# A change to a kernel

A Trainium2 kernel in Tile. Each change is traced through the code before it is run; then its result is given, and at the end why.

## The inputs

From the reference program:

~~~python
D_MODEL = 1024
BATCH = 1
SEQ = 512
DEPTH = 1
DEC_BATCH = 1
DEC_SEQ = 512
PAST_LEN = 128
PLE_DIM = 256
M_HEADS = 4
M_QK = 128
M_V = 256
M_CHUNK = 64
M_CONV = 5
A_HEADS = 8
A_NOPE = 128
A_ROPE = 64
A_V = 128
Q_LORA = 256
KV_LORA = 256
ROPE_THETA = 10000.0
Q_BLOCK = 128
D_FF = -(-(8 * D_MODEL) // (3 * 256)) * 256
EPS = 1e-6
M_QK_W = 2 * M_HEADS * M_QK
M_V_W = M_HEADS * M_V
M_GATE_W = 4 * M_HEADS
MERGE_W = 2 * D_MODEL
IN_SIZES = (M_QK_W, M_V_W, M_V_W, M_GATE_W, Q_LORA, KV_LORA, A_ROPE, MERGE_W)
IN_W = M_QK_W + 2 * M_V_W + M_GATE_W + Q_LORA + KV_LORA + A_ROPE + MERGE_W
kernel_name = "hybrid_mlstm_mla_encoder"
_drawn_inputs = setup_inputs
def setup_inputs(seed: int = 0) -> dict:
    key = jax.random.key(seed)
    ks = jax.random.split(key, 32)
    def nrm(k, shape, scale):
        return jax.random.normal(k, shape, jnp.float32) * scale
    def gain(k, shape):
        return 1.0 + 0.05 * jax.random.normal(k, shape, jnp.float32)
    i_bias = nrm(ks[10], (DEPTH, 2 * M_HEADS), 0.1)
    f_bias = 3.0 + nrm(ks[11], (DEPTH, 2 * M_HEADS), 0.5)
    return {
        "x_prompt": nrm(ks[0], (BATCH, SEQ, D_MODEL), 1.0),
        "x_sample": nrm(ks[1], (DEC_BATCH, DEC_SEQ, D_MODEL), 1.0),
        "p_prompt": nrm(ks[2], (DEPTH, BATCH, SEQ, PLE_DIM), 1.0),
        "p_sample": nrm(ks[3], (DEPTH, DEC_BATCH, DEC_SEQ, PLE_DIM), 1.0),
        "g_mix": gain(ks[4], (DEPTH, D_MODEL)),
        "w_in": nrm(ks[5], (DEPTH, D_MODEL, IN_W), D_MODEL ** -0.5),
        "b_gate": jnp.concatenate([i_bias, f_bias], axis=-1),
        "conv_w": nrm(ks[6], (DEPTH, M_CONV, M_QK_W), M_CONV ** -0.5),
        "g_mhead": gain(ks[7], (DEPTH, M_V_W)),
        "w_mo": nrm(ks[8], (DEPTH, M_V_W, D_MODEL), M_V_W ** -0.5),
        "g_q": gain(ks[9], (DEPTH, Q_LORA)),
        "w_uq": nrm(ks[12], (DEPTH, Q_LORA, A_HEADS * (A_NOPE + A_ROPE)), Q_LORA ** -0.5),
        "g_kv": gain(ks[13], (DEPTH, KV_LORA)),
        "w_ukv": nrm(ks[14], (DEPTH, KV_LORA, A_HEADS * (A_NOPE + A_V)), KV_LORA ** -0.5),
        "w_ao": nrm(ks[15], (DEPTH, A_HEADS * A_V, D_MODEL), (A_HEADS * A_V) ** -0.5),
        "w_out": nrm(ks[16], (DEPTH, D_MODEL, D_MODEL), D_MODEL ** -0.5),
        "g_ffn": gain(ks[17], (DEPTH, D_MODEL)),
        "w_gate": nrm(ks[18], (DEPTH, D_MODEL, D_FF), D_MODEL ** -0.5),
        "w_up": nrm(ks[19], (DEPTH, D_MODEL, D_FF), D_MODEL ** -0.5),
        "w_down": nrm(ks[20], (DEPTH, D_FF, D_MODEL), D_FF ** -0.5),
        "w_ple": nrm(ks[21], (DEPTH, PLE_DIM, D_MODEL), PLE_DIM ** -0.5),
        "w_ple_gate": nrm(ks[22], (DEPTH, D_MODEL, D_MODEL), D_MODEL ** -0.5),
        "g_final": gain(ks[23], (D_MODEL,)),
    }
def setup_inputs(seed=0):
    import zlib
    import numpy as np
    out = dict(_drawn_inputs(seed))
    spreads = {}
    factors = {'g_mhead': 17.293, 'g_q': 8.0, 'g_kv': 8.0, 'g_ffn': 6.006}
    for name, (base, spread) in spreads.items():
        noise = np.random.default_rng([zlib.crc32(name.encode()), seed]).standard_normal(out[name].shape)
        drawn = base * np.exp(spread * noise) if base else spread * noise
        out[name] = __import__('jax').numpy.asarray(drawn.astype(out[name].dtype))
    for name, factor in factors.items():
        out[name] = (out[name] * factor).astype(out[name].dtype)
    return out
~~~

## The kernel

This version passes the check below. Parts that the changes do not touch are left out, as marked.

~~~python
from contextlib import ExitStack
import concourse.bass as bass
import concourse.tile as tile
from concourse import mybir
from concourse._compat import with_exitstack
F32 = mybir.dt.float32
F32R = mybir.dt.float32r
I32 = mybir.dt.int32
AF = mybir.ActivationFunctionType
ALU = mybir.AluOpType
PSUM = bass.MemoryType.PSUM
DRAM = bass.MemoryType.DRAM
P = 128
T = 512
NB = T // P
G = 2
D = 1024
KD = D // P
# ... lines 19 to 23 left out
NEG = -1.0e30
# ... lines 25 to 30 left out
NCOL = 80
W8 = {}
for _n in ["gate"]:
    W8[_n] = 0
for _h in range(MH):
    for _i, _n in enumerate(["q", "k", "v0", "v1", "o0", "o1"]):
        W8[f"{_n}{_h}" if len(_n) == 1 else f"{_n[0]}{2 * _h + int(_n[1])}"] = 1 + 6 * _h + _i
for _i in range(2):
    W8[f"cq{_i}"] = 25 + _i
    W8[f"ckv{_i}"] = 27 + _i
for _i in range(8):
    W8[f"gm{_i}"] = 29 + _i
    W8[f"ga{_i}"] = 37 + _i
    W8[f"mo{_i}"] = 45 + _i
    W8[f"ao{_i}"] = 53 + _i
    W8[f"out{_i}"] = 61 + _i
    W8[f"pg{_i}"] = 69 + _i
for _i in range(NF):
    W8[f"fg{_i}"] = 77 + _i
    W8[f"fu{_i}"] = 77 + NF + _i
NW8 = 77 + 2 * NF
FWD_OFF = [0, 4, 7, 9]
BWD_OFF = [0, 1, 3, 6]
@with_exitstack
def encoder_kernel(ctx: ExitStack, tc: tile.TileContext, a):
    nc = tc.nc
    pinned = [False]
    class Engine:
        def __init__(self, e):
# ... lines 60 to 72 stand in the diff
    ids = [0]
    def nm(s):
        ids[0] += 1
        return f"{s}_{ids[0]}"
    class Slots:
        def __init__(self, name, side=None, **bufs):
            self.ctx = ExitStack()
            self.pool = self.ctx.enter_context(tc.tile_pool(name=name, bufs=1, side=side, reuse_waits="tile"))
# ... lines 81 to 85 left out
    WP = Slots("WP", wst=2, whi=2, wlo=2)
    EV = Slots("EV", ch=2, bk=2)
# ... lines 88 to 94 left out
            t = self.tags[n]
            return self.pool.tile([P, T], F32, name=nm(n), tag=t, bufs=self.bufs[t])
    pb = [None]
    def banks(name, bufs, **tags):
        if pb[0]:
            pb[0].ctx.close()
        pb[0] = Banks(name, bufs, tags) if name else None
    def bank(n="mm"):
# ... lines 103 to 109 stand in the diff
        return cols[:, o : o + 1]
    one = cp.tile([P, 1], F32, name="one")
    GP.memset(one, 1.0)
    onesr = cp.tile([P, P], F32R, name="onesr")
    GP.tensor_copy(out=onesr, in_=one.to_broadcast([P, P]))
    ones = onesr.bitcast(F32)
    rcol = [cp.tile([P, 2 * NB], F32, name=f"rcol{g}") for g in range(G)]
    hg = cp.tile([P, 8], F32, name="hg")
    V.tensor_scalar(out=hg, in0=cols[:, 24:32], scalar1=0.5, scalar2=None, op0=ALU.mult)
    def lo_of(out, src, hi, e=V):
        e.tensor_tensor(out=out, in0=src, in1=hi.bitcast(F32), op=ALU.subtract)
    def split(src, sl, tag, n, e=V):
        hi = sl(tag, n + "h", F32R)
        S.copy(hi, src)
        lo = sl(tag, n + "l", F32R)
        lo_of(lo, src, hi, e)
        return hi, lo
# ... lines 127 to 133 stand in the diff
        lo_of(lo[:, :n], st[:, :n], hi[:, :n])
        return hi, lo
    last_mm = [None]
    def proj1(w, x, nk=KD, off=0, bn="mm", tok=slice(0, T), mid=None):
        whi, wlo = w
        bk = bank(bn)[:, tok]
        for k in range(nk):
            c = slice(off + k * P, off + (k + 1) * P)
            if mid and k == nk - 3:
                mid()
            hi, lo = (v[:, tok] for v in x[k])
            E.matmul(bk, whi[:, c], hi, start=k == 0, stop=False)
            E.matmul(bk, whi[:, c], lo, start=False, stop=False)
            last_mm[0] = E.matmul(bk, wlo[:, c], hi, start=False, stop=k == nk - 1)
        return bk
    def w8(name):
        return weight(a["w8"][W8[name]])
    def rsqrt(src, n, scale):
# ... lines 152 to 155 left out
        V.tensor_scalar(out=v, in0=src, scalar1=scale, scalar2=EPS, op0=ALU.mult, op1=ALU.add)
        sh = tl("ri", I32)
        V.tensor_scalar(out=sh, in0=v.bitcast(I32), scalar1=1, scalar2=None, op0=ALU.logical_shift_right)
        y0 = tl("ry", I32) if w == 8 else sh
        V.tensor_scalar(out=y0, in0=sh, scalar1=-1, scalar2=MAGIC, op0=ALU.mult, op1=ALU.add)
        y = y0.bitcast(F32)
        t = tl("rt")
        V.tensor_tensor(out=t, in0=y, in1=y, op=ALU.mult)
        V.tensor_tensor(out=t, in0=t, in1=v, op=ALU.mult)
        t2 = tl("ru")
        V.scalar_tensor_tensor(out=t2, in0=t, scalar=-10.0 / 3, in1=t, op0=ALU.add, op1=ALU.mult)
        y1 = tl("rx") if w == 8 else y
        V.scalar_tensor_tensor(out=y1, in0=t2, scalar=5.0, in1=y, op0=ALU.add, op1=ALU.mult)
        t = tl("rt")
        V.tensor_tensor(out=t, in0=y1, in1=y1, op=ALU.mult)
        V.scalar_tensor_tensor(out=t, in0=t, scalar=-27.0 / 1024, in1=v, op0=ALU.mult, op1=ALU.mult)
        y2 = tl("rw") if w == 8 else t2
        V.scalar_tensor_tensor(out=y2, in0=t, scalar=0.5625, in1=y1, op0=ALU.add, op1=ALU.mult)
# ... lines 174 to 181 left out
    def spread(r, diag, b0=0, nb=NB):
        rh = sm.tile([P, 8], F32R, name=nm("rh"), tag="rh", bufs=2)[:, 0 : 2 * nb]
        V.tensor_copy(out=rh, in_=r)
        rl = sm.tile([P, 8], F32, name=nm("rl"), tag="rl", bufs=2)[:, 0 : 2 * nb]
        V.tensor_tensor(out=rl, in0=r, in1=rh.bitcast(F32), op=ALU.subtract)
        bc = bank("rbc")[:, b0 * P : (b0 + nb) * P]
        for i, v in enumerate((rh.bitcast(F32), rl)):
            dg = diag()[:, 0 : nb * P]
            V.tensor_tensor(
                out=dg.rearrange("p (a b) -> p a b", a=nb),
                in0=ident[:, None, :].to_broadcast([P, nb, P]),
# ... lines 193 to 197 left out
    def spread_f32(r, b0=0, nb=NB, bn="rbc"):
        bc = bank(bn)
        for i in range(nb):
            E.matmul(
                bc[:, (b0 + i) * P : (b0 + i + 1) * P], r[:, 2 * i : 2 * i + 1].to_broadcast([P, P]), ident,
# ... lines 203 to 215 left out
        def add(self, src, keep=False, tok=slice(0, T)):
            q = self.sl(self.tag, "sq")
            S.activation(out=q[:, tok], in_=src[:, tok], func=AF.Square)
            if self.sq and not keep:
                V.tensor_tensor(out=self.sq[0][:, tok], in0=self.sq[0][:, tok], in1=q[:, tok], op=ALU.add)
            else:
                self.sq.append(q)
        def rstd_bank(self, n, b0=0, nb=NB):
            return rstd_bank(self.sq, n, self.sl, None, b0, nb)
    def gsplit(src, gcol, sl, tag, n):
        hi = sl(tag, n + "h", F32R)
        S.activation(out=hi, in_=src, func=AF.Copy, scale=gcol)
        lo = sl(tag, n + "l", F32R)
        V.scalar_tensor_tensor(out=lo, in0=src, scalar=gcol, in1=hi.bitcast(F32), op0=ALU.mult, op1=ALU.subtract)
        return hi, lo
    LAT = Slots("LAT", "right", raw=8)
    H = Slots("H", h=32, rs=2)
    MC = Slots("MC", sel=2)
    X0 = Slots("X0", x=16, raw=2, tr=15)
    R = Slots("R", "right", r=12, tr=2)
    h, rs1 = [], []
    xs = [[X0("x", "x") for _ in range(KD)] for _ in range(G)]
    def split_x(g):
        h.append([gsplit(xs[g][k], col("g_mix", k), H, "h", "h") for k in range(KD)])
    def norm_x(g):
        q = xs[g]
        for k in range(KD):
            if k in (2, 5):
                GP.tensor_tensor(out=q[k], in0=q[k], in1=q[k], op=ALU.mult)
            else:
                S.activation(out=q[k], in_=q[k], func=AF.Square)
        for i, j, e in ((2, 5, GP), (0, 1, V), (3, 4, GP), (6, 7, V), (0, 3, V), (2, 6, V), (0, 2, V)):
            e.tensor_tensor(out=q[i], in0=q[i], in1=q[j], op=ALU.add)
        t = H("rs", "rs1")
# ... lines 250 to 259 stand in the diff
        return t
    early = {}
    split_x(0)
# ... lines 263 to 269 stand in the diff
    early["cq0", 1] = raw(proj1(wq, h[1]))
    norm_x(0)
    norm_x(1)
    def hproj(w, g, out, bk=None):
        V.tensor_tensor(out=out, in0=rs1[g], in1=proj1(w, h[g]) if bk is None else bk, op=ALU.mult)
        return out
    gsd = [dr.tile([64, T], F32, name=f"gsd{g}") for g in range(G)]
    rid = [dr.tile([16, T], F32, name=f"rid{i}") for i in range(2)]
    lfd = dr.tile([16, T], F32, name="lfd")
    for g in range(G):
        s = EV("ch", "gsb")
        V.tensor_tensor(out=s, in0=early["gate", g], in1=rs1[g], op=ALU.mult)
        S.activation(out=s, in_=s, func=AF.Identity, bias=col("b_gate"))
# ... lines 283 to 290 stand in the diff
            early[n, g] = raw(proj1(w, h[g]))
    X0.close()
    nmr = MC.pool.tile([P, T], F32R, name="nmr")
    mcols = [MC.pool.tile([P, 5, NB, 2, 4], F32, name=f"mcols{g}") for g in range(G)]
    identr = MC.pool.tile([P, P], F32R, name="identr")
    V.tensor_copy(out=identr, in_=ident)
    aug = MC.pool.tile([P, 2, NB, 2], F32, name="aug")
# ... lines 298 to 308 stand in the diff
    def row(n):
        return R("r", n)[0:64]
# ... lines 311 to 317 stand in the diff
    V.reciprocal(out=z, in_=z)
    V.tensor_tensor(out=z, in0=u, in1=z, op=ALU.mult)
    V.tensor_tensor(out=u, in0=z, in1=z, op=ALU.mult)
    V.tensor_scalar(out=q, in0=u, scalar1=1.0 / 17, scalar2=None, op0=ALU.mult)
    for n in (15, 13, 11, 9, 7, 5, 3):
        V.scalar_tensor_tensor(out=q, in0=q, scalar=1.0 / n, in1=u, op0=ALU.add, op1=ALU.mult)
# ... lines 324 to 336 stand in the diff
    ri = row("ri")
    rf = row("rf")
    flip(rf, rf_n)
    flip(ri, ri_n)
    b = row("b")
    rmask = row("rm")
    GP.memset(rmask, 1.0)
    GP.memset(rmask.rearrange("p (a b) -> p a b", a=NB)[:, :, 0:1], 0.0)
    V.tensor_tensor_scan(out=b, data0=rmask, data1=rf, initial=0.0, op0=ALU.mult, op1=ALU.add)
    A = [row(f"A{d}") for d in range(NB)]
    V.tensor_tensor(out=A[0], in0=ri, in1=b, op=ALU.subtract)
    M = row("M")
    mprev = sm.tile([64, 4], F32, name="mprev")
    GP.memset(mprev, 0.0)
# ... lines 351 to 358 left out
    for d in range(1, NB):
        GP.tensor_copy(out=A[d][:, (NB - d) * P : T], in_=A[0][:, (NB - d) * P : T])
# ... lines 361 to 370 left out
    V.tensor_tensor(out=em, in0=b, in1=M, op=ALU.add)
    S.activation(out=em, in_=em, func=AF.Exp, scale=-1.0)
    V.tensor_scalar(out=M, in0=M, scalar1=-1.0, scalar2=None, op0=ALU.mult)
# ... lines 374 to 376 left out
    V.tensor_tensor(out=nmr[64:128], in0=Mn, in1=nmr[0:64].bitcast(F32), op=ALU.subtract)
    for d in range(NB + 1):
        src = A[d] if d < NB else em
        fl = row("fl")
        flip(fl, src)
        tp = bank("tpc")
        for j in range(NB):
            E.transpose(tp[:, j * 64 : (j + 1) * 64], fl[:, j * P : (j + 1) * P], ident[0:64, 0:64])
        t4 = tp[:, 0 : NB * 64].rearrange("p (a d x) -> p a d x", a=NB, d=2)
        for g in range(G):
            V.tensor_copy(out=mcols[g][:, d], in_=t4[:, :, :, 4 * g : 4 * g + 4])
    M1 = Slots("M1", qk=8, tr=4, to=4, va=4, S=8)
    R.close()
    M2 = Slots("M2", w=1, ph=2, pl=2, hm=2)
    hzd = [[dr.tile([P, T], F32, name=f"hzd{g}_{c}") for c in range(8)] for g in range(G)]
    mst = [None] * MH
    def mlstm_proj(hd):
        qk = [[None, None] for _ in range(G)]
        for qi, nme in enumerate(["q", "k"]):
            w = w8(f"{nme}{hd}")
            ch = 4 * qi + hd
            for g in range(G):
# ... lines 399 to 401 left out
                S.activation(out=acc, in_=bk, func=AF.Copy, scale=cw[2])
# ... lines 403 to 408 left out
                S.activation(out=bk, in_=acc, func=AF.Tanh, scale=0.5)
# ... lines 410 to 412 left out
        wv = [w8(f"v{2 * hd + c}") for c in range(2)]
        for g in range(G):
            v2 = [M1("va", "va", F32R, (P, NB, 258)) for _ in range(2)]
            for i in range(2):
                GP.tensor_copy(out=v2[i][:, :, 256:258], in_=aug[:, i])
            bks = [bank(), bank()]
            for i in range(NB):
                out = bks[i // 2][:, 256 * (i % 2) : 256 * (i % 2) + 256]
                tb = slice(i * P, (i + 1) * P)
                for k in range(KD):
                    whi, wlo = wv[k // 4]
                    n = slice(256 * (k % 4), 256 * (k % 4) + 256)
                    hi, lo = h[g][k]
                    E.matmul(out, hi[:, tb], whi[:, n], start=k == 0, stop=False)
                    E.matmul(out, lo[:, tb], whi[:, n], start=False, stop=False)
                    E.matmul(out, hi[:, tb], wlo[:, n], start=False, stop=k == KD - 1)
            for i in range(NB):
# ... lines 430 to 432 left out
                S.activation(out=hi_, in_=src, func=AF.Copy, scale=sc)
                V.scalar_tensor_tensor(
                    out=lo_, in0=src, scalar=sc, in1=hi_.bitcast(F32), op0=ALU.mult, op1=ALU.subtract
# ... lines 436 to 438 left out
        for g in range(G):
            (qh, ql), (kh, kl) = qk[g]
            st = []
            for j in range(NB):
# ... lines 443 to 447 left out
                s = M1("S", "st")
                S.activation(out=s, in_=bk, func=AF.Copy, scale=0.25 * P**-0.5)
                st.append(s)
            sts.append(st)
        to = [[None] * 2 for _ in range(G)]
        for c in range(2):
            w = w8(f"o{2 * hd + c}")
# ... lines 455 to 460 stand in the diff
        st = sts[g]
        hm = M2("hm", "hm", F32, (P, NB, 256))
        ssq = sm.tile([P, NB], F32, name=nm("ssm"), tag="ssm", bufs=2)
        dn = sm.tile([P, 2 * NB], F32, name=nm("dn"), tag="dn", bufs=2)
        rc = sm.tile([P, 2 * NB], F32, name=nm("rc"), tag="rc", bufs=2)
        for d in range(2):
            sel = MC("sel", "sel", F32R, (P, P))
            rw = 32 * d + 4 * g + hd
            GP.tensor_copy(out=sel, in_=esel[:, rw : rw + 1].to_broadcast([P, P]))
# ... lines 470 to 481 left out
            for j in range(NB):
                blocks = range(j, NB) if d == 0 else range(0, j + 1)
                for n, i in enumerate(blocks):
                    src = b1 if i == j else b0
                    S.activation(
# ... lines 487 to 489 left out
                        bias=mcols[g][:, abs(i - j), j, d, hd : hd + 1],
                    )
                lo_i, hi_i = blocks[0], blocks[-1] + 1
                cc = slice(offs[j] * P, (offs[j] + len(blocks)) * P)
                V.tensor_tensor(out=w[:, cc], in0=w[:, cc], in1=st[j][:, lo_i * P : hi_i * P], op=ALU.mult)
            S.copy(phi, w)
            lo_of(plo, w, phi)
            for i in range(NB):
# ... lines 498 to 515 left out
                if d == 0:
                    S.activation(out=hm[:, i, :], in_=bk[:, 0:256], func=AF.Copy, scale=rc[:, e : e + 1])
# ... lines 518 to 520 left out
                        op0=ALU.mult, op1=ALU.add,
                    )
                    S.activation(out=bk[:, 0:256], in_=hm[:, i, :], func=AF.Square, accum_out=ssq[:, i : i + 1])
        rs = rsqrt(ssq, NB, 1.0 / 256)
        for i in range(NB):
            V.tensor_scalar(out=hm[:, i, :], in0=hm[:, i, :], scalar1=rs[:, i : i + 1], scalar2=None, op0=ALU.mult)
        for c in range(2):
            tp = bank("ht")
# ... lines 529 to 536 stand in the diff
        for j, (n, gn, g) in enumerate(pairs):
            sq = [M1("tr", "sq") for _ in range(2)]
            for i in range(2):
                S.activation(out=sq[i], in_=early[f"{n}{i}", g], func=AF.Square)
            GP.tensor_tensor(out=sq[0], in0=sq[0], in1=sq[1], op=ALU.add)
            sumsq(pc[:, 8 * j : 8 * j + 8], sq[:1])
        ro = sm.tile([P, 32], F32, name="ro")
        for j, (n, gn, g) in enumerate(pairs):
# ... lines 545 to 556 left out
    for hd in range(MH):
        for g in range(G):
            if (hd, g) == LATN:
                lat_norms()
            mlstm_chain(hd, g)
        if hd < MH - 1:
            mlstm_proj(hd + 1)
    tmd = [[dr.tile([P, T], F32, name=f"tmd{g}_{c}") for c in range(KD)] for g in range(G)]
    tad = [[dr.tile([P, T], F32, name=f"tad{g}_{c}") for c in range(KD)] for g in range(G)]
    def merge_gate(name, dst, c):
        w = w8(f"{name}{c}")
# ... lines 568 to 574 stand in the diff
    M2.close()
    M1.close()
    MC.close()
    banks("P2", dict(mm=2, pj=1, sc=2, tp=2, av=1), mm="mm", pj="pj", sc="sc", tp="pt", av="av")
    Q = Slots("Q", tr=3, qkv=12, qst=4, p=3, ph=1, pl=1)
    QL = Slots("QL", lat=16)
    lat = {}
    for n in ("ckv", "cq"):
        lat[n] = [[split(early[f"{n}{i}", g], QL, "lat", n) for i in range(2)] for g in range(G)]
    LAT.close()
    WX = Slots("WX", "right", wst=2, s3=2, wp=1)
    vd = [[dr.tile([NB, P, T], F32, name=f"vd{g}{i}") for i in range(2)] for g in range(G)]
    for half in range(2):
        whi, wlo = weight(a["wv"][half])
        for g in range(G):
            for i in range(NB):
                bk = bank()
                for k in range(2):
                    n = slice(T * k, T * k + T)
                    hi, lo = (x[:, i * P : (i + 1) * P] for x in lat["ckv"][g][k])
                    E.matmul(bk, hi, whi[:, n], start=k == 0, stop=False)
                    E.matmul(bk, lo, whi[:, n], start=False, stop=False)
# ... lines 597 to 608 stand in the diff
        V.tensor_tensor(out=r[0:n], in0=src[0:n], in1=cos[0:n], op=ALU.mult)
        s = Q("tr", "rs")
        for i in range(nblk):
            o = i ^ 1
            V.tensor_tensor(
                out=s[32 * o : 32 * o + 32], in0=src[32 * i : 32 * i + 32], in1=sin[32 * i : 32 * i + 32], op=ALU.mult
            )
        V.tensor_tensor(out=r[0:n], in0=r[0:n], in1=s[0:n], op=ALU.add)
        return r
# ... lines 618 to 624 stand in the diff
        for o in (0, 64):
            S.copy(kh[o : o + 64], r[0:64])
        for o in (0, 64):
            V.tensor_tensor(out=kl[o : o + 64], in0=r[0:64], in1=kh[0:64].bitcast(F32), op=ALU.subtract)
        kst.append((kh, kl))
    scale = (128 + 64) ** -0.5
    qst = [[None] * 2 for _ in range(G)]
    def attn_proj(hd, g, wa):
        if hd % 2 == 0:
            r = rope(proj1(wa, lat["cq"][g], 2, 0, "pj"), 4)
            st0 = Q("qst", "qs0", F32R)
            st1 = Q("qst", "qs1", F32R)
            S.copy(st0[0:64], r[0:64])
            S.copy(st1[64:128], r[64:128])
            V.tensor_tensor(out=st0[64:128], in0=r[0:64], in1=st0[0:64].bitcast(F32), op=ALU.subtract)
            V.tensor_tensor(out=st1[0:64], in0=r[64:128], in1=st1[64:128].bitcast(F32), op=ALU.subtract)
            qst[g] = [st0, st1]
        qn = split(proj1(wa, lat["cq"][g], 2, 256, "pj"), Q, "qkv", "qn")
# ... lines 643 to 649 stand in the diff
        (qh, ql), (nh, nl), (vh, vl), q2 = ops
        kh, kl = kst[g]
        ph = Q("ph", "aph", F32R, (P, NB, T))
        pl = Q("pl", "apl", F32R, (P, NB, T))
        for i in range(NB):
            c = slice(i * P, (i + 1) * P)
            bk = bank("sc")
            E.matmul(bk, qh[:, c], nh, start=True, stop=False)
# ... lines 658 to 663 left out
            V.tensor_scalar(out=mx[:, 1:2], in0=mx[:, 0:1], scalar1=-scale, scalar2=None, op0=ALU.mult)
            p = Q("p", "p")
            S.activation(out=p, in_=bk, func=AF.Exp, bias=mx[:, 1:2], scale=scale, accum_out=mx[:, 2:3])
            V.reciprocal(out=mx[:, 3:4], in_=mx[:, 2:3])
            if i != 1:
                S.activation(out=p, in_=p, func=AF.Copy, scale=mx[:, 3:4])
            else:
                V.tensor_scalar(out=p, in0=p, scalar1=mx[:, 3:4], scalar2=None, op0=ALU.mult)
            tp = bank("pt")
            for j in range(NB):
                E.transpose(tp[:, j * P : (j + 1) * P], p[:, j * P : (j + 1) * P], ident)
            tp3 = tp.rearrange("p (a b) -> p a b", a=NB)
            S.copy(ph[:, :, c], tp3)
            lo_of(pl[:, :, c], tp3, ph[:, :, c])
        ob = bank("av")
        for j in range(NB):
            c = slice(j * P, (j + 1) * P)
            E.matmul(ob, vh[:, c], ph[:, j], start=j == 0, stop=False)
            E.matmul(ob, vl[:, c], ph[:, j], start=False, stop=False)
# ... lines 683 to 692 stand in the diff
    def op(name, n, dt):
        return (H if name in ("P1", "P2", "P7", "P6") else late["OP"])("h", n, dt)
    class Ops:
        def __init__(self, raw, tmp, sums):
            self.raw, self.tmp, self.sums = raw, tmp, sums
            self.r, self.t, self.x = {}, {}, {}
        def get(self, n, k):
            if (n, k) not in self.r:
                self.r[n, k] = self.raw({"a": 0, "b": 1, "c": 0, "d": 1}[n], k + 4 * (n in "cd"))
            return self.r[n, k]
        def part(self, name, k):
            if name in ("P1", "P2", "P3"):
# ... lines 705 to 711 stand in the diff
                add(out=t, in0=t, in1=self.get("a", k), op=ALU.subtract)
            elif name == "P5":
# ... lines 714 to 721 stand in the diff
            for k in ks:
                if len(x) == k:
                    src = self.part(name, k)
                    hi = op(name, "xh", F32R)
                    S.copy(hi, src)
                    lo = op(name, "xl", F32R)
                    lo_of(lo, src, hi)
                    x.append((hi, lo))
# ... lines 730 to 734 left out
    def wsplit(src):
        n, t = src.shape[-1], wpair()
        hi, lo = t[:, 0:n], t[:, n : 2 * n]
        S.copy(hi, src)
        lo_of(lo, src, hi)
        return hi, lo
    class Seven:
        def __init__(self, srcs, kh, ops, out):
            n = kh * P
# ... lines 744 to 753 stand in the diff
                src = a11
            elif name == "P2":
                src = a12
            elif name == "P7":
                src = WX("s3", "s3")[:, :n]
                GP.tensor_tensor(out=src, in0=a11, in1=a21, op=ALU.add)
                GP.tensor_tensor(out=a21, in0=a21, in1=a22, op=ALU.add)
            elif name == "P6":
                GP.tensor_tensor(out=a11, in0=a11, in1=a21, op=ALU.add)
                src = a11
            elif name == "P5":
                src = a21
            elif name == "Q4":
                src = a22
            else:
                GP.tensor_tensor(out=a12, in0=a12, in1=a11, op=ALU.add)
                src = a12
            return wsplit(src)
        def product(self, name):
            whi, wlo = self.weights(name)
            b, first = {"P1": ("b1", 1), "P6": ("b1", 0), "P5": ("b1", 0), "P3": ("b1", 0), "P2": ("b0", 1),
                        "P7": ("b2", 1), "Q4": ("b2", 0)}[name]
            if first:
                self.bk[b] = bank(b)
            bk = self.bk[b]
            sk = dict(skip_group_check=True)
            for k in range(self.kh):
                c = slice(k * P, (k + 1) * P)
                hi, lo = self.ops.x[name][k]
# ... lines 783 to 788 stand in the diff
        if head:
            order = [(0, "P1"), (0, "P2"), (1, "P1"), (1, "P2"), (0, "P7"), (0, "P6"), (0, "P5"), (0, "Q4"), (1, "P7"), (0, "P3")]
        for i in range(1 if head else 0, len(quads)):
            for n in ("P6", "+P1", "P5", "+P2", "Q4", "+P7", "P3"):
                if n[0] != "+":
                    order.append((i, n))
# ... lines 795 to 807 stand in the diff
            if name in ("P1", "P6", "P5"):
                t = late["OP"]("ev", "u")
                S.copy(t, bk["b1"])
                keep[name] = t
            if name in ("P2", "P5", "Q4"):
                t = keep[{"P2": "P1", "P5": "P5", "Q4": "P6"}[name]]
                b = bk["b0" if name == "P2" else "b2"]
                V.tensor_tensor(out=t, in0=b, in1=t, op=ALU.add if name == "P2" else ALU.subtract)
                put({"P2": (0, 0), "P5": (1, 1), "Q4": (1, 0)}[name], t)
            if name == "P3":
                put((0, 1), bk["b1"])
        return out
    evn = [0]
    def ev4(n):
        evn[0] += 1
# ... lines 823 to 836 stand in the diff
        merge_gate(*bulk.pop(0))
    for hd in range(AH):
        if hd < AH - 1:
            wa = weight(a["wa"][hd + 1])
# ... lines 841 to 852 stand in the diff
    Q.close()
    late["OP"] = Slots("OP", h=24, sg=4, ev=8)
    z1d = [[dr.tile([P, T], F32, name=f"z1d{g}_{c}") for c in range(KD)] for g in range(G)]
    yr = [[None] * KD for _ in range(G)]
    banks("PF", dict(b0=2, b1=3, b2=2, sp=1), b0="b0", b1="b1", b2="b2", sp="sp")
    def put_z(c):
        def put(at, t):
# ... lines 860 to 866 stand in the diff
            cc, g = c + 4 * at[0], at[1]
            z = load4(z1d[g][cc])
            y = load(tad[g][cc], late["OP"] if c == 0 else X2, "sg" if c == 0 else "x")
            V.scalar_tensor_tensor(out=y, in0=y, scalar=1.0, in1=t, op0=ALU.add, op1=ALU.mult)
            V.tensor_tensor(out=y, in0=y, in1=z, op=ALU.add)
            yr[g][cc] = y
        return put
    oops = Ops(lambda g, k: load(ozd[g][k], X2, "x"), lambda: late["OP"]("ev", "t"), lambda n: V if n == "P7" else GP)
    def pair(kind, c, ops, put):
        return ops, lambda: Seven([a["w8"][W8[f"{kind}{i}"]] for i in (c, c + 4)], 4, ops, outputs(put))
    chain([pair("mo", c, hops, put_z(c)) for c in range(4)] + [pair("ao", c, oops, put_y(c)) for c in range(4)])
    y = [[None] * KD for _ in range(G)]
    for g in range(G):
        for k in (0, 4, 1, 5, 2, 6, 3, 7):
            t = yr[g][k]
            hi = H("h", "yh", F32R)
            S.activation(out=hi, in_=t, func=AF.Copy, scale=0.5)
            lo = H("h", "yl", F32R)
            V.scalar_tensor_tensor(out=lo, in0=t, scalar=0.5, in1=hi.bitcast(F32), op0=ALU.mult, op1=ALU.subtract)
            y[g][k] = (hi, lo)
    OP = late["OP"]
    banks("P3", dict(mm=5, tp=1, bc=2), mm="mm", tp="ssc", bc="rbc")
# ... lines 889 to 902 left out
        V.scalar_tensor_tensor(out=t, in0=x2[g][k], scalar=col("g_ffn", k), in1=rs2[g], op0=ALU.mult, op1=ALU.mult)
        return t
    h2 = Ops(hn, lambda: OP("ev", "t"), lambda n: GP if n == "Q4" else V)
    def spread2(g):
        rs2[g] = spread_f32(r2[g])
    def out_proj(g, c, mid=None):
        bk = proj1(w8(f"out{c}"), y[g], mid=mid)
        x = load(a[f"x{g}"][c], X2, "x", "x2")
        V.tensor_tensor(out=x, in0=x, in1=bk, op=ALU.add)
# ... lines 912 to 915 left out
    pp, wple = [], []
    for c in range(KD):
        pinned[0] = c == KD - 1
        out_proj(1, c, {0: lambda: sums(0), 1: lambda: spread2(0)}.get(c))
        if c == 0:
            inv(0)
        if 2 <= c < 6:
            h2.need("P1", [c - 2])
            h2.need("P2", [c - 2])
        if c == 3:
            pp = [[split(load(a[f"p{g}"][k], OP, "ev"), OP, "h", "pl") for k in range(2)] for g in range(G)]
# ... lines 927 to 933 stand in the diff
    todo = [(c, g) for c in range(KD) for g in range(G)]
# ... lines 935 to 946 stand in the diff
    inv(1)
    emb(1)
    spread2(1)
    emb(2)
    for k in range(4):
        h2.get("b", k)
        h2.get("d", k)
        emb(1)
        h2.need("P7", [k])
        emb(1)
    emb(len(todo))
    pinned[0] = False
    for n in ("P6", "P3", "P5", "Q4"):
        h2.need(n)
    banks("PF", dict(b0=2, b1=3, b2=2, sp=1), b0="b0", b1="b1", b2="b2", sp="sp")
    actd = {}
    sgn = [0]
    def sg_tile():
        sl_, tag = ((H, "rs"), (OP, "sg"), (EV, "ch"), (OP, "sg"), (EV, "bk"))[sgn[0] % 5]
        sgn[0] += 1
        return sl_(tag, "sg")
    def gate_up(f1, f2):
        sg, ac = {}, {}
        def gate(at, t):
            sg[at] = sg_tile()
            S.activation(out=sg[at], in_=t, func=AF.Silu)
        def up(at, t):
            e = V if at == (0, 1) else GP
            e.tensor_tensor(out=sg[at], in0=sg[at], in1=t, op=ALU.mult)
            ac[at] = sg[at]
            if len(ac) == 4:
                a_, b_, c_, d_ = (ac[x] for x in ((0, 0), (0, 1), (1, 0), (1, 1)))
                t1, t3, t2, t4 = (OP("ev", "t") for _ in range(4))
                GP.tensor_tensor(out=t1, in0=a_, in1=b_, op=ALU.subtract)
                GP.tensor_tensor(out=t3, in0=b_, in1=d_, op=ALU.subtract)
                GP.tensor_tensor(out=t2, in0=t3, in1=a_, op=ALU.subtract)
# ... lines 983 to 989 stand in the diff
    class Loaded:
        def __init__(self, f0, nk):
            self.f0, self.nk, self.x = f0, nk, {}
        def need(self, name):
            if name not in self.x:
                self.x[name] = []
                for j in range(self.nk):
                    src = load(actd[self.f0 + j, name], OP, "ev")
                    hi = op(name, "xh", F32R)
                    S.copy(hi, src)
                    lo = op(name, "xl", F32R)
                    lo_of(lo, src, hi)
                    self.x[name].append((hi, lo))
    def add_to(c1, c2):
        def put(to, b, op=ALU.add):
            V.tensor_tensor(out=to, in0=to, in1=b, op=op)
        def out(name, bk):
            if name == "P1":
                put(x2[0][c1], bk["b1"])
            elif name == "P2":
                put(x2[0][c1], bk["b0"])
            elif name == "P6":
                put(x2[0][c2], bk["b1"], ALU.subtract)
            elif name == "P5":
                put(x2[1][c2], bk["b1"], ALU.subtract)
                put(x2[1][c2], bk["b2"])
            elif name == "Q4":
                put(x2[0][c2], bk["b2"])
            elif name == "P3":
# ... lines 1019 to 1026 left out
    quads, f0 = [], 0
    for nf in FF_PARTS:
        for j in range(nf // 2):
            quads += gate_up(f0 + j, f0 + j + nf // 2)
        f0 += nf
    f0 = 0
    for pi, nf in enumerate(FF_PARTS):
        quads += down(pi, f0, nf // 2)
        f0 += nf
    chain(quads, head=True)
    banks("P4", dict(mm=5, tp=1, bc=2), mm="mm", tp="ssc", bc="rbc")
    x3 = [[None] * KD for _ in range(G)]
    for c in range(KD):
        for g in range(G):
            x3[g][c] = split(x2[g][c], H, "h", "x")
# ... lines 1042 to 1048 stand in the diff
        for k in range(KD):
            if mid and k == 4:
                mid()
            whi, wlo = ws[k // 4]
            c = slice(k % 4 * P, k % 4 * P + P)
            hi, lo = (v[:, tok] for v in x[k])
            E.matmul(bk, whi[:, c], hi, start=k == 0, stop=False)
            E.matmul(bk, whi[:, c], lo, start=False, stop=False)
            E.matmul(bk, wlo[:, c], hi, start=False, stop=k == KD - 1)
        return bk
    def embed(c, g, bk, tok=slice(0, T), bp=None, keep=False):
        bp = load(emd[g][c], OP, "ev") if bp is None else bp
        t, x = sl("h", "pt")[:, tok], x2[g][c][:, tok]
        S.activation(out=t, in_=bk, func=AF.Tanh, scale=0.5)
        V.scalar_tensor_tensor(out=t, in0=t, scalar=1.0, in1=bp[:, tok], op0=ALU.add, op1=ALU.mult)
        V.scalar_tensor_tensor(out=x, in0=t, scalar=0.5, in1=x, op0=ALU.mult, op1=ALU.add)
        ss[g].add(x2[g][c], keep, tok)
    def finish(g, cs, b0=0, nb=NB):
        tok, n = slice(b0 * P, (b0 + nb) * P), nb * P
        per = T // n
        for c0 in range(cs[0], cs[-1] + 1, per):
            ob = sl("h", "o")
            for i in range(per):
                c = c0 + i
                V.scalar_tensor_tensor(
# ... lines 1074 to 1080 stand in the diff
    def spread3(g, b0=0, nb=NB):
        rs2[g] = spread_f32(r2[g], b0, nb)
    for c in range(LEAD):
        w = halves(c)
        for g in range(G):
            embed(c, g, proj2(w, x3[g]))
    for c in range(LEAD, KD):
        embed(c, 0, proj2(halves(c), x3[0]))
    w = halves(LEAD)
    pinned[0] = True
# ... lines 1091 to 1093 left out
        bk = proj2(w, x3[1], mid=(lambda: sums(0)) if s == 0 else (lambda: spread3(0)) if s == 1 else None)
# ... lines 1095 to 1103 left out
    bps = [load(emd[1][c], OP, "ev") for c in range(KD - 2, KD)]
    toks = [slice(0, T // 2), slice(T // 2, T)]
    H0 = NB // 2
    bk = [proj2(ws[0], x3[1], toks[0])]
# ... lines 1108 to 1128 left out
    rs2[1] = rs_
    finish(1, list(range(KD)), H0, H0)
    pinned[0] = False
    OP.close()
    H.close()
    EV.close()
    WP.close()
    X2.close()
# ... lines 1137 to 1142 stand in the diff
    import numpy as np
    f = np.float32
    i = {k: np.asarray(v) for k, v in inputs.items()}
    def chunked(w):
        k, n = w.shape
        return np.ascontiguousarray(w.reshape(k // P, P, n // P, P).transpose(2, 1, 0, 3)).reshape(n // P, P, k)
    def tr(x):
        return np.ascontiguousarray(x.T).reshape(-1, P, T)
# ... lines 1151 to 1157 left out
    for hd in range(MH):
# ... lines 1159 to 1162 left out
    w8 = chunked(np.concatenate(cols_, axis=1))
    for hd in range(MH):
        v = w_in[:, 1024 + 256 * hd : 1024 + 256 * hd + 256].reshape(2, 4, P, 256)
        w8[W8[f"v{2 * hd}"] : W8[f"v{2 * hd}"] + 2] = v.transpose(0, 2, 1, 3).reshape(2, P, D)
    assert w8.shape == (NW8, P, D), w8.shape
# ... lines 1168 to 1174 left out
    for hd in range(AH):
# ... lines 1176 to 1178 left out
    wple = chunked(i["w_ple"][0]).reshape(2, 4, P, 256).transpose(0, 2, 1, 3).reshape(2, P, 1024)
# ... lines 1180 to 1183 left out
    cols = np.zeros((P, NCOL), f)
    def put(name, v):
        o, n = COLS[name]
        cols[:, o : o + n] = v
    for n in ("g_mix", "g_ffn", "g_final", "g_mhead", "g_q", "g_kv"):
        put(n, i[n].reshape(-1, P).T)
    cols[64:72, COLS["b_gate"][0]] = i["b_gate"][0][0:8]
    cols[96:104, COLS["b_gate"][0]] = i["b_gate"][0][8:16]
# ... lines 1192 to 1194 left out
    cos, sin = np.cos(ang).astype(f), np.sin(ang).astype(f)
    s, t = np.meshgrid(ar(P), ar(P), indexing="ij")
    mask = np.stack([np.where(t < s, f(NEG), f(0)), np.where(t > s, f(NEG), f(0))])
    esel = (ar(P)[:, None] % 64 == ar(64)[None, :]).astype(f)
    d = dict(
        x0=tr(i["x_prompt"][0]), x1=tr(i["x_sample"][0]), p0=tr(i["p_prompt"][0, 0]), p1=tr(i["p_sample"][0, 0]),
        w8=w8, wa=wa, wv=wv, wple=wple, cols=cols, ident=np.eye(P, dtype=f),
        cos=np.concatenate([cos] * 4), sin=np.concatenate([sin, -sin] * 2),
        mask=mask, esel=esel,
# ... lines 1204 to 1220 left out
~~~

## The check

Each version is built for the chip and then run in the instruction-level simulator with its race detector on. The run must end, and the outputs must be finite and agree with the reference within bounds. A version can fail by a data race, a semaphore race, a deadlock, NaN or inf, wrong values, a read of memory that it has not written, or a refusal by the build. The simulator fills memory that was never written with NaN and refuses most reads of bytes that still belong to an earlier tile. Tile gives a tile its slot at its first write; tiles of one tag take their slots in the order in which the code first writes them, while other ready work may be reordered; a deadlock over slots is found when the kernel is built.

## Change 1, to the kernel above

~~~diff
--- before.py
+++ after.py
@@ -60,13 +60,19 @@
             self.e = e
         def __getattr__(self, name):
             f = getattr(self.e, name)
+            if not pinned[0]:
+                return f
             def call(*args, **kw):
                 r = f(*args, **kw)
-                if pinned[0]:
-                    tc.keep_in_program_order(r)
+                tc.keep_in_program_order(r)
                 return r
             return call
     V, S, E, GP = (Engine(e) for e in (nc.vector, nc.scalar, nc.tensor, nc.gpsimd))
+    queued = [False]
+    def dma(out, in_):
+        r = nc.sync.dma_start(out, in_)
+        if queued[0]:
+            tc.keep_in_program_order(r)
     cp = ctx.enter_context(tc.tile_pool(name="const", bufs=1))
     sm = ctx.enter_context(tc.tile_pool(name="sm", bufs=1))
     dr = ctx.enter_context(tc.tile_pool(name="dr", bufs=1, space=DRAM))
@@ -103,7 +109,7 @@
         return pb[0](n)
     banks("P1", dict(mm=2, sc=2, tp=2, bc=2), mm="mm", sc="sT nm", tp="ssc tpc vtp ht", bc="bc bd rbc")
     cols = cp.tile([P, NCOL], F32, name="cols")
-    nc.sync.dma_start(cols, a["cols"])
+    dma(cols, a["cols"])
     ident = cp.tile([P, P], F32, name="ident")
     def col(name, i=0):
         o = COLS[name][0] + i
@@ -127,7 +133,7 @@
     def weight(src):
         n = src.shape[-1]
         st = WP("wst", "wst", F32, (P, 1024))
-        nc.sync.dma_start(st[:, :n], src)
+        dma(st[:, :n], src)
         hi = WP("whi", "whi", F32R, (P, 1024))
         S.copy(hi[:, :n], st[:, :n])
         lo = WP("wlo", "wlo", F32R, (P, 1024))
@@ -250,10 +256,10 @@
         S.copy(t, rstd_bank(q[:1], D, X0, rcol[g]))
         rs1.append(t)
     for k in range(KD):
-        nc.sync.dma_start(xs[0][k], a["x0"][k])
+        dma(xs[0][k], a["x0"][k])
         if k == 0:
             wg = w8("gate")
-    nc.sync.dma_start(ident, a["ident"])
+    dma(ident, a["ident"])
     def raw(bk, sl=LAT):
         t = sl("raw", "raw")
         S.copy(t, bk)
@@ -263,7 +269,7 @@
     early["gate", 0] = raw(proj1(wg, h[0]), X0)
     wq = w8("cq0")
     for k in range(KD):
-        nc.sync.dma_start(xs[1][k], a["x1"][k])
+        dma(xs[1][k], a["x1"][k])
     early["cq0", 0] = raw(proj1(wq, h[0]))
     split_x(1)
     early["gate", 1] = raw(proj1(wg, h[1]), X0)
@@ -283,8 +289,8 @@
         for d in range(2):
             for i in range(2):
                 lo = 64 + 32 * i + 4 * d
-                nc.sync.dma_start(rid[i][8 * d + 4 * g : 8 * d + 4 * g + 4], s[lo : lo + 4])
-        nc.sync.dma_start(gsd[g], s[0:64])
+                dma(rid[i][8 * d + 4 * g : 8 * d + 4 * g + 4], s[lo : lo + 4])
+        dma(gsd[g], s[0:64])
     for n in ("cq1", "ckv0", "ckv1"):
         w = w8(n)
         for g in range(G):
@@ -298,11 +304,11 @@
     GP.memset(aug, 0.0)
     GP.memset(aug[:, 0, :, 0:1], 1.0)
     esel = MC.pool.tile([P, 64], F32, name="esel")
-    nc.sync.dma_start(esel, a["esel"])
+    dma(esel, a["esel"])
     masks = []
     for d in range(2):
         st = R("tr", "mst")
-        nc.sync.dma_start(st[:, 0:P], a["mask"][d])
+        dma(st[:, 0:P], a["mask"][d])
         m = MC.pool.tile([P, P], F32R, name=f"mask{d}")
         V.tensor_copy(out=m, in_=st[:, 0:P])
         masks.append(m)
@@ -311,7 +317,7 @@
     def dense(n):
         return R.pool.tile([P, 64], F32, name=n)
     lf, u, z, q = dense("lf"), dense("u"), dense("z"), dense("q")
-    nc.sync.dma_start(lf, rid[1].rearrange("r (c t) -> (r c) t", c=8))
+    dma(lf, rid[1].rearrange("r (c t) -> (r c) t", c=8))
     V.scalar_tensor_tensor(out=u, in0=lf, scalar=-1.0, in1=lf, op0=ALU.mult, op1=ALU.min)
     S.activation(out=u, in_=u, func=AF.Exp)
     V.tensor_scalar(out=z, in0=u, scalar1=2.0, scalar2=None, op0=ALU.add)
@@ -324,13 +330,13 @@
     V.scalar_tensor_tensor(out=q, in0=q, scalar=1.0, in1=z, op0=ALU.add, op1=ALU.mult)
     V.tensor_scalar(out=lf, in0=lf, scalar1=0.0, scalar2=None, op0=ALU.min)
     V.scalar_tensor_tensor(out=lf, in0=q, scalar=-2.0, in1=lf, op0=ALU.mult, op1=ALU.add)
-    nc.sync.dma_start(lfd.rearrange("r (c t) -> (r c) t", c=8), lf)
+    dma(lfd.rearrange("r (c t) -> (r c) t", c=8), lf)
     ri_n = row("rin")
     rf_n = row("rfn")
     for t, r in ((ri_n, rid[0]), (rf_n, lfd)):
         GP.memset(t, 0.0)
         for d in range(2):
-            nc.sync.dma_start(t[32 * d : 32 * d + 8], r[8 * d : 8 * d + 8])
+            dma(t[32 * d : 32 * d + 8], r[8 * d : 8 * d + 8])
     def flip(dst, src):
         V.tensor_copy(out=dst[0:32], in_=src[0:32])
         V.tensor_copy(out=dst[32:64], in_=src[32:64, ::-1])
@@ -455,6 +461,8 @@
             for g in range(G):
                 to[g][c] = hproj(w, g, M1("to", "to"))
                 S.activation(out=to[g][c], in_=to[g][c], func=AF.Tanh, scale=0.5)
+                hc = hg[:, 2 * hd + c : 2 * hd + c + 1]
+                S.activation(out=to[g][c], in_=to[g][c], func=AF.Identity, scale=hc, bias=hc)
         mst[hd] = (sts, va, to)
     def mlstm_chain(hd, g):
         sts, va, to = mst[hd]
@@ -529,8 +537,8 @@
             for i in range(NB):
                 E.transpose(tp[:, i * P : (i + 1) * P], hm[:, i, c * P : (c + 1) * P], ident)
             zt = EV("ch", "hz")
-            V.scalar_tensor_tensor(out=zt, in0=to[g][c], scalar=1.0, in1=tp, op0=ALU.add, op1=ALU.mult)
-            nc.sync.dma_start(hzd[g][2 * hd + c], zt)
+            V.tensor_tensor(out=zt, in0=to[g][c], in1=tp, op=ALU.mult)
+            dma(hzd[g][2 * hd + c], zt)
     def lat_norms():
         pairs = [(n, gn, g) for n, gn in (("ckv", "g_kv"), ("cq", "g_q")) for g in range(G)]
         pc = bank("ssc")
@@ -568,7 +576,7 @@
         for g in range(G):
             t = hproj(w, g, EV("bk", "tg"))
             S.activation(out=t, in_=t, func=AF.Tanh, scale=0.5)
-            nc.sync.dma_start(dst[g][c], t)
+            dma(dst[g][c], t)
     bulk = [(n, d, c) for c in range(KD) for n, d in (("gm", tmd), ("ga", tad))]
     for _ in range(BULK[0]):
         merge_gate(*bulk.pop(0))
@@ -597,12 +605,12 @@
                     E.matmul(bk, hi, wlo[:, n], start=False, stop=k == 1)
                 t = EV(("ch", "bk")[i % 2], "av")
                 S.copy(t, bk)
-                nc.sync.dma_start(vd[g][half][i], t)
+                dma(vd[g][half][i], t)
     ozd = [[dr.tile([P, T], F32, name=f"ozd{g}_{c}") for c in range(AH)] for g in range(G)]
     cos = Q.pool.tile([P, T], F32, name="cos")
-    nc.sync.dma_start(cos, a["cos"])
+    dma(cos, a["cos"])
     sin = Q.pool.tile([P, T], F32, name="sin")
-    nc.sync.dma_start(sin, a["sin"])
+    dma(sin, a["sin"])
     def rope(src, nblk):
         n = 32 * nblk
         r = Q("tr", "rp")
@@ -618,7 +626,7 @@
     kst = []
     for g in range(G):
         gs = Q("tr", "gs")
-        nc.sync.dma_start(gs[0:64], gsd[g])
+        dma(gs[0:64], gsd[g])
         r = rope(gs, 2)
         kh = Q.pool.tile([P, T], F32R, name=f"kh{g}")
         kl = Q.pool.tile([P, T], F32R, name=f"kl{g}")
@@ -643,7 +651,7 @@
         kn = split(proj1(wa, lat["ckv"][g], 2, 512, "pj"), Q, "qkv", "kn")
         vt = Q("tr", "avt")
         c = hd % 4 * P
-        nc.sync.dma_start(vt.rearrange("p (a b) -> p a b", a=NB), vd[g][hd // 4].rearrange("a p c -> p a c")[:, :, c : c + P])
+        dma(vt.rearrange("p (a b) -> p a b", a=NB), vd[g][hd // 4].rearrange("a p c -> p a c")[:, :, c : c + P])
         vn = split(vt, Q, "qkv", "vn", GP)
         return qn, kn, vn, qst[g][hd % 2]
     def attn(hd, g, ops):
@@ -683,10 +691,10 @@
             E.matmul(ob, vh[:, c], pl[:, j], start=False, stop=j == NB - 1)
         o = EV("ch", "oz")
         S.copy(o, ob)
-        nc.sync.dma_start(ozd[g][hd], o)
+        dma(ozd[g][hd], o)
     def load(src, sl=EV, tag="bk", n="ld"):
         t = sl(tag, n)
-        nc.sync.dma_start(t, src)
+        dma(t, src)
         return t
     late = {}
     NAMES = ("P1", "P2", "P7", "P6", "P5", "Q4", "P3")
@@ -705,7 +713,7 @@
                 return self.get({"P1": "a", "P2": "c", "P3": "d"}[name], k)
             add = self.sums(name).tensor_tensor
             if name == "P7":
-                t = self.t[k] = self.tmp()
+                t = self.t[k] = self.tmp() or self.get("b", k)
                 add(out=t, in0=self.get("b", k), in1=self.get("d", k), op=ALU.subtract)
             elif name == "P6":
                 t = self.t[k]
@@ -714,8 +722,9 @@
                 t = self.get("a", k)
                 add(out=t, in0=t, in1=self.get("b", k), op=ALU.subtract)
             else:
-                t = self.t[k]
-                add(out=t, in0=t, in1=self.get("c", k), op=ALU.add)
+                t = self.get("c", k)
+                add(out=t, in0=t, in1=self.get("a", k), op=ALU.subtract)
+                add(out=t, in0=t, in1=self.get("d", k), op=ALU.subtract)
             return t
         def need(self, name, ks=range(4)):
             x = self.x.setdefault(name, [])
@@ -744,10 +753,10 @@
             st = []
             for sl, src in zip((WP, WX), srcs):
                 t = sl("wst", "wst", F32, (P, 1024))
-                nc.sync.dma_start(t[:, : 2 * n], src)
+                dma(t[:, : 2 * n], src)
                 st += [t[:, 0:n], t[:, n : 2 * n]]
             self.st, self.n, self.kh, self.ops, self.out = st, n, kh, ops, out
-            self.bk = {}
+            self.bk, self.hook = {}, None
         def weights(self, name):
             n, (a11, a12, a21, a22) = self.n, self.st
             if name == "P1":
@@ -783,6 +792,8 @@
                 E.matmul(bk, whi[:, c], hi, start=bool(first) and k == 0, stop=False, **sk)
                 E.matmul(bk, whi[:, c], lo, start=False, stop=False, **sk)
                 E.matmul(bk, wlo[:, c], hi, start=False, stop=k == self.kh - 1, **sk)
+            if name == "P3" and self.hook:
+                self.hook()
             self.out(name, self.bk)
     def chain(quads, head=False, look=4):
         order = [(0, n) for n in ("P1", "P2", "P7")]
@@ -795,13 +806,18 @@
                 elif i + 1 < len(quads):
                     order.append((i + 1, n[1:]))
         made = {}
+        queued[0] = True
+        def make(i):
+            if i < len(quads) and i not in made:
+                made[i] = quads[i][1]()
         for at, (q, n) in enumerate(order):
             for i, m in order[at : at + look + 1]:
                 quads[i][0].need(m)
-            for i, m in order[at : at + 2]:
-                if i not in made:
-                    made[i] = quads[i][1]()
+            make(q)
+            if n == "P3":
+                made[q].hook = lambda q=q: make(q + 2)
             made[q].product(n)
+        queued[0] = False
     def outputs(put):
         keep = {}
         def out(name, bk):
@@ -823,14 +839,15 @@
         return EV(("ch", "bk")[evn[0] % 2], n)
     def load4(src):
         t = ev4("ld")
-        nc.sync.dma_start(t, src)
+        dma(t, src)
         return t
+    stage = [(H, "rs"), (H, "rs"), (EV, "bk"), (EV, "bk")]
+    raws = [0]
     def hraw(g, k):
-        t = load(hzd[g][k], X2, "x")
-        S.activation(out=t, in_=t, func=AF.Copy, scale=hg[:, k : k + 1])
-        return t
-    tmps = [(H, "rs"), (H, "rs"), (EV, "bk"), (EV, "bk")]
-    hops = Ops(hraw, lambda: (lambda s: s[0](s[1], "t"))(tmps.pop(0)), lambda n: V if n == "P7" else GP)
+        raws[0] += 1
+        return load(hzd[g][k], *stage[raws[0] % 4])
+    hops = Ops(hraw, None, lambda n: V if n == "P7" else GP)
+    hops.tmp = lambda: None
     wa = weight(a["wa"][0])
     ops = [attn_proj(0, g, wa) for g in range(G)]
     for _ in range(BULK[1]):
@@ -841,12 +858,15 @@
         else:
             QL.close()
             X2 = Slots("X2", "right", x=16)
-            for n in ("P1", "P2", "P7"):
-                hops.need(n)
+            hops.r = {}
+            hops.raw = lambda g, k: load(hzd[g][k], X2, "x")
         for g in range(G):
             attn(hd, g, ops[g])
             if hd < AH - 1:
                 ops[g] = attn_proj(hd + 1, g, wa)
+            if hd in HOPS:
+                for n in ("P1", "P2", "P7", "P6"):
+                    hops.need(n, [2 * HOPS.index(hd) + g])
         for _ in range(BULK[2 + hd]):
             merge_gate(*bulk.pop(0))
     assert not bulk
@@ -860,7 +880,7 @@
             cc, g = c + 4 * at[0], at[1]
             m = load4(tmd[g][cc])
             V.scalar_tensor_tensor(out=m, in0=m, scalar=1.0, in1=t, op0=ALU.add, op1=ALU.mult)
-            nc.sync.dma_start(z1d[g][cc], m)
+            dma(z1d[g][cc], m)
         return put
     def put_y(c):
         def put(at, t):
@@ -927,7 +947,7 @@
         if c == 5:
             st = [sl_("wst", "wst", F32, (P, 1024)) for sl_ in (WX, WX)]
             for i in range(2):
-                nc.sync.dma_start(st[i], a["wple"][i])
+                dma(st[i], a["wple"][i])
             wpn[0] = 2
             wple.append(wsplit(st[0][:, 0:T]))
     emd = [[dr.tile([P, T], F32, name=f"emd{g}_{c}") for c in range(KD)] for g in range(G)]
@@ -935,12 +955,12 @@
     def emb(n):
         for _ in range(n):
             c, g = todo.pop(0)
-            if c // 2 == len(wple):
+            while len(wple) < min(4, c // 2 + 2):
                 i = len(wple)
                 wple.append(wsplit(st[i // 2][:, i % 2 * T : i % 2 * T + T]))
             t = ev4("em")
             S.copy(t, proj1(wple[c // 2], pp[g], 2, (c % 2) * 256))
-            nc.sync.dma_start(emd[g][c], t)
+            dma(emd[g][c], t)
     emb(2)
     sums(1)
     emb(1)
@@ -983,7 +1003,7 @@
                 GP.tensor_tensor(out=t4, in0=t2, in1=c_, op=ALU.add)
                 for n, t_ in zip(NAMES, (a_, c_, t3, t2, t1, t4, d_)):
                     actd[f1, n] = dr.tile([P, T], F32, name=nm("actd"))
-                    nc.sync.dma_start(actd[f1, n], t_)
+                    dma(actd[f1, n], t_)
         def make(kind, put):
             return h2, lambda: Seven([a["w8"][W8[f"{kind}{f}"]] for f in (f1, f2)], 4, h2, outputs(put))
         return [make("fg", gate), make("fu", up)]
@@ -1042,7 +1062,7 @@
     ss = [SumSq(sl, "h") for _ in range(G)]
     def halves(c):
         st = (WP, WX)[c % 2]("wst", "wst", F32, (P, 1024))
-        nc.sync.dma_start(st, a["w8"][W8[f"pg{c}"]])
+        dma(st, a["w8"][W8[f"pg{c}"]])
         return [wsplit(st[:, j * T : (j + 1) * T]) for j in range(2)]
     def proj2(ws, x, tok=slice(0, T), mid=None):
         bk = bank()[:, tok]
@@ -1074,7 +1094,7 @@
                     out=ob[:, i * n : (i + 1) * n], in0=x2[g][c][:, tok], scalar=col("g_final", c), in1=rs2[g],
                     op0=ALU.mult, op1=ALU.mult,
                 )
-            nc.sync.dma_start(
+            dma(
                 a[f"out{g}"][c0 : c0 + per][:, :, tok].rearrange("c p t -> p c t"),
                 ob.rearrange("p (c t) -> p c t", c=per),
             )
@@ -1137,6 +1157,7 @@
     WX.close()
     banks(None, None)
 LEAD = 2
+HOPS = (4, 5)
 LATN = (3, 0)
 BULK = [10, 2, 1, 1, 0, 2, 0, 0, 0, 0]
 def _layout(inputs):
~~~

### Trace

1. Hunks, in the diff's order.
 - `Engine`: `pinned[0]` is now tested at attribute lookup. A new `dma` wraps `nc.sync.dma_start` and pins order while `queued[0]`.
 - Most hunks: `nc.sync.dma_start` becomes `dma` with the same operands.
 - `mlstm_proj`: an extra Identity with scale and bias `hc` on `to` tiles. `zt` becomes `to*tp`, and the scale in `hraw` goes.
 - `Ops.part`: P7 may work in place on `b`. Q4 is rebuilt in place on `c` and reads `a` and `d`; it no longer uses `self.t`.
 - `chain`: a Seven is made at its first use or by a hook at P3, for `q + 2`, and DMAs are kept in program order.
 - `hops`: raws go through `stage` (H `rs`, EV `bk`), with needs at `hd` 4 and 5, then `hops.r = {}` and reloads into X2.
 - `emb`: `wple` is split one chunk earlier. `HOPS = (4, 5)` is new.

2. `Engine`. `add = self.sums(name).tensor_tensor` is looked up inside `part` and called there, so `pinned[0]` cannot change between lookup and call. No `V.x` is stored across a switch in printed lines. Closed.

3. Gate algebra. Before: `(tanh+1)*tp`, then times `hg[:, k]`. After: `hc*tanh + hc`, times `tp`, with `hc = hg[:, 2*hd+c]`, and the store goes to `hzd[g][2*hd+c]`, the same index k. The Trainium skill's ScalarE page gives `func(scale * in + bias)` with per-partition pointers; `hg` is written from `cols` long before. The values agree.

4. Early `hops`: are the H slots free at `hd` 4? `bulk` has 16 entries. `BULK` gives 10, then 2, then 1, 1, 0, 2 for `hd` 0 to 3, a sum of 16. So the last reader of `h` and `rs1` is emitted at `hd` 3. P1, P2, P7, P6 make 4 names x 4 k x 2 = 32 tiles of H `h=32`. It fits.

5. `stage` rotation for k = 0. `raws` becomes 1, 2, 3, 4: `a` in H `rs`, `c` in EV `bk`, `b` in EV `bk`, `d` in H `rs`. P7 does `b -= d`, then P6 does `b -= a`. At k = 1 each tag replaces tiles whose last readers are already emitted. The k values are 0, 1 at `hd` 4 and 2, 3 at `hd` 5, so `len(x) == k` holds each time. Would P5 read the altered `b`? At `hd` 7 `hops.r = {}` and `raw` reloads from `hzd`, so P5 gets unaltered a, b. No fault here.

6. Q4 algebra. Old: `t = b - d - a`, plus `c`. New: after P5, `a` holds `a - b`, so `c - (a - b) - d` is the same sum. Is P5 always first? In `chain` P5 precedes Q4 in both orders, and before the FFN the loop is `("P6", "P3", "P5", "Q4")`. P2 has split `c` before Q4 edits it. Values are right.

7. `chain` hooks. Quad q holds one WP `wst` and one WX `wst`, two slots each. Quads 0 and 1 are made at their P1, and q+2 by the hook at P3 of q, before its P1 is emitted in quad q+1. The queued order: could a lookahead load wait on a slot freed only by a later DMA? `oops` loads use X2 `x`, whose old `hops` tiles are released by subtractions and splits. `Loaded` loads use OP `ev`. The `u` tiles there are freed by vector, scalar or GpSimd work without a DMA, and the `t1..t4` tiles are stored in the call that makes them. No cycle is seen.

8. `emb`: at c = 0 two chunks exist, at c = 2 three, of which chunk 0 is finished. `wpair` is left out, so its rotation is not judged.

9. New lifetimes from Q4. For `oops` and `hops` the raws sit in X2 `x` (16) and the splits in OP `h` (24), so different tags. For `h2`, the slot used by `hn` is left out (lines 889-902). Can printed capacities settle it?
 `a` and `c` of four k, 8 tiles, are first written at `c` 2 to 5, and `b`, `d`, 8 more, before P7. All have readers in the needs after `emb`: P6 and P5 read `a`, P5 reads `b`, P3 reads `d`, Q4 reads `c`.
 X2 `x=16` is filled by the 16 `x2` tiles. H `h=32` holds `y[1]` (16) plus P1 and P2 (16) during `out_proj(1, ...)`, so it has no room for `a` and `c`. EV `ch` and `bk` have two slots each, turned over by `ev4`. OP `ev=8` must hold four `t` tiles from P7 to P6 and the transient `p` loads. OP `sg=4` holds four.
 OP `h=24` has 8 `pl` tiles at that time, leaving exactly 16, the number of raws. A single tag serving all raws can only be OP `h`. A mixed placement over `ev` and `sg` is not excluded.

10. With raws in OP `h`, run the loop. P6 goes to H. P3 writes 8 tiles into the slots of the spent `pl`. P5: `a_k -= b_k` needs no slot, so the four `b` slots free up for hi0, lo0, hi1, lo1. For the next tiles, `a0` and `d0` are now held by Q4's subtractions, but those also need no slot and may run. P5 completes: 16 tiles live, plus `c0` to `c3`, so 20 of 24.

11. Q4: hi0, lo0 take two of four free slots (22), then `c0` frees one (21). hi1, lo1 give 23, then 22 after `c1`. hi2, lo2 give 24, then 23 after `c2`. hi3 gives 24: P3 8, P5 8, Q4 7, `c3` 1. lo3 needs a 25th slot, yet `lo_of(lo, src, hi)` itself still reads `c3`.
 Can anything else free one? P3 and P5 splits are read by matmuls through the whole FFN gate and up quads, which need Q4 with all four pairs. So lo3 waits on a release that waits on lo3.
 In the old code the Q4 source was `self.t[k]` in OP `ev`, and `c` was released by the add, which allocates nothing in `h`; 24 splits fitted exactly. No reordering cures the new count.

12. Weighing. Steps 2 to 7 find values, first writes and queue order sound. Step 11 finds a slot cycle on every schedule if `c3` of `h2` lives in OP `h`, which step 9's capacities make likely though the line naming the tag is not printed. The forecast is a deadlock over slots found at build, with a pass the alternative if the raws lie elsewhere.

Verdict before the run: it deadlocks (chance of passing: 38 in 100).

### Result

The version deadlocked.

~~~text
DeadlockException: Deadlock detected!
Tile xl_2055_11008 (needed by I-11009, InstTensorTensor from kernel.py::126) is waiting for a slot of tag 'h' of pool 'OP' (bufs=24); all of that tag's slots are held by hn_1941_10590, xh_2032_10950, xh_2034_10954, xh_2036_10958, xh_2038_10962, xh_2040_10967, xh_2042_10972, xh_2044_10977, xh_2046_10982, xh_2048_10988, xh_2050_10994, xh_2052_11000, xh_2054_11006, xl_2033_10952, xl_2035_10956, xl_2037_10960, xl_2039_10964, xl_2041_10969, xl_2043_10974, xl_2045_10979, xl_2047_10984, xl_2049_10990, xl_2051_10996, xl_2053_11002.
Tile wp_2116_11365 (needed by I-11366, InstTensorCopy from kernel.py::747) is waiting for a slot of tag 'whi' of pool 'WP' (bufs=2); all of that tag's slots are held by wp_2079_11152, wp_2098_11285.
Tile b2_2101_11308 (needed by I-11309, InstMatmult from kernel.py::792) is waiting for a slot of tag 'b2' of pool 'PF' (bufs=2); all of that tag's slots are held by b2_2073_11101, b2_2083_11176.
Tile wp_2140_11533 (needed by I-11534, InstTensorCopy from kernel.py::747) is waiting for a slot of tag 'wp' of pool 'WX' (bufs=1); all of that tag's slots are held by wp_2126_11438.
If the tiles on a line above must be live at the same time, raise bufs= for their tag or give some of them another tag.
  line 1238, in kernel: with tile.TileContext(nc, schedule_with_timeline_sim=True) as tc:
~~~

## Trying a fix

Step 11 found this fault. The 24 slots of `OP` tag `h` are held by twelve `xh`, eleven `xl` and `hn_1941_10590`, likely `c3`; `xl_2055_11008` is lo3, written from that tile at line 126. For `h2` Q4's source must again be `self.t[k]`; `hops` and `oops` can stay in place.

~~~diff
--- before.py
+++ after.py
@@ -704,4 +704,5 @@
         def __init__(self, raw, tmp, sums):
             self.raw, self.tmp, self.sums = raw, tmp, sums
+            self.own = False
             self.r, self.t, self.x = {}, {}, {}
         def get(self, n, k):
@@ -722,4 +723,7 @@
                 t = self.get("a", k)
                 add(out=t, in0=t, in1=self.get("b", k), op=ALU.subtract)
+            elif self.own:
+                t = self.t[k]
+                add(out=t, in0=t, in1=self.get("c", k), op=ALU.add)
             else:
                 t = self.get("c", k)
@@ -924,4 +928,5 @@
         return t
     h2 = Ops(hn, lambda: OP("ev", "t"), lambda n: GP if n == "Q4" else V)
+    h2.own = True
     def spread2(g):
         rs2[g] = spread_f32(r2[g])
~~~

For `h2` the add reads `c` and writes the `ev` tile, so `c3` is released before lo3 needs its slot; P3, P5 and Q4 splits fill exactly 24. The four `ev` tiles live until Q4 as in the passing kernel, and the sum b - d - a + c is unchanged. The main risk is a second fault in the feed-forward chain, whose ordered DMAs and hooks the deadlock may have hidden. The other three waits look like consequences of the first. Chance of passing: 80 in 100.

The patched version passed the check.

The pass confirms that `h2` fits again and that no second fault blocks the feed-forward chain; the patched version was not run on a chip. The patch cures the fault and gives up the in-place Q4 for `h2` only, holding four `ev` tiles longer. "must again be `self.t[k]`" is too strong: writing the last subtraction's result into another tile outside `OP` tag `h` would also release `c`. That `hn_1941_10590` is `c3` rests on left-out lines.

## Why change 1 failed

The deciding rule is slot arithmetic, from the code: `need` writes `hi`, then `lo`, and `lo_of(lo, src, hi)` still reads `src`, so a source in the same tag as its splits costs one slot beyond them. Before the change the Q4 source was the P7 tile in `OP` tag `ev`, and the add that read `c` released it without taking a slot of `h`.

On a chip. The build stops while the instructions are being ordered, so no program exists and nothing reaches a chip.

The trace in hindsight. The forecast of a deadlock was right, and step 11 decided it: its count is the one in the message. Step 9 rested on left-out lines: the tag of `hn` was inferred from capacities, with a mixed placement left open, and the message confirms `OP` `h` for the raw that matters. Step 8 left `wpair` unjudged; the waiting `wp` tiles were followers, since the patched version leaves their lines alone and passes. It also keeps the `dma` queue and the hooks, so step 7's finding of no load cycle is borne out for that version. No second fault showed.

To carry over. When an edit changes which tile is the source of a hi/lo split, count the splits' tag with the source included: a source in the same tag as its splits needs one slot more until the last `lo` is written.
